# A change to a kernel

A Trainium2 kernel in raw Bass. Each change is traced through the code before it is run; then its result is given, and at the end why.

## The inputs

From the reference program:

~~~python
D_MODEL = 1024
BATCH = 1
SEQ = 512
DEPTH = 1
HEAD_DIM = 64
N_HEADS_SB = 8
N_HEADS_FOX = 8
D_SB = N_HEADS_SB * HEAD_DIM
D_FOX = N_HEADS_FOX * HEAD_DIM
D_MIX = D_SB + D_FOX
D_IN = 3 * D_SB + 3 * D_FOX + N_HEADS_FOX
D_FF = 2816
D_PLE = 256
BLOCK_Q = 128
EPS = 1e-6
FFN_RES_WEIGHT = 0.5
FORGET_BIAS_INIT = 3.0
kernel_name = "hybrid_stickbreak_fox_macaron_block"
_drawn_inputs = setup_inputs
def setup_inputs(seed: int = 0) -> dict:
    key = jax.random.key(seed)
    ks = iter(jax.random.split(key, 32))
    def dense(shape, fan_in):
        return jax.random.normal(next(ks), (DEPTH,) + shape, jnp.float32) * (fan_in ** -0.5)
    def gain(dim):
        return 1.0 + 0.02 * jax.random.normal(next(ks), (DEPTH, dim), jnp.float32)
    inp = {}
    inp["x"] = jax.random.normal(next(ks), (BATCH, SEQ, D_MODEL), jnp.float32)
    inp["p"] = jax.random.normal(next(ks), (DEPTH, BATCH, SEQ, D_PLE), jnp.float32)
    inp["ffn1_pre_g"] = gain(D_MODEL)
    inp["ffn1_w_gate"] = dense((D_MODEL, D_FF), D_MODEL)
    inp["ffn1_w_up"] = dense((D_MODEL, D_FF), D_MODEL)
    inp["ffn1_w_down"] = dense((D_FF, D_MODEL), D_FF)
    inp["ffn1_post_g"] = gain(D_MODEL)
    inp["mix_pre_g"] = gain(D_MODEL)
    inp["w_in"] = dense((D_MODEL, D_IN), D_MODEL)
    inp["b_forget"] = FORGET_BIAS_INIT + 0.5 * jax.random.normal(next(ks), (DEPTH, N_HEADS_FOX), jnp.float32)
    inp["sb_group_g"] = gain(D_SB)
    inp["fox_group_g"] = gain(D_FOX)
    inp["w_out"] = dense((D_MIX, D_MODEL), D_MIX)
    inp["mix_post_g"] = gain(D_MODEL)
    inp["ffn2_pre_g"] = gain(D_MODEL)
    inp["ffn2_w_gate"] = dense((D_MODEL, D_FF), D_MODEL)
    inp["ffn2_w_up"] = dense((D_MODEL, D_FF), D_MODEL)
    inp["ffn2_w_down"] = dense((D_FF, D_MODEL), D_FF)
    inp["ffn2_post_g"] = gain(D_MODEL)
    inp["ple_pre_g"] = gain(D_MODEL)
    inp["w_ple_gate"] = dense((D_MODEL, D_MODEL), D_MODEL)
    inp["w_ple_proj"] = dense((D_PLE, D_MODEL), D_PLE)
    inp["ple_post_g"] = gain(D_MODEL)
    return inp
def setup_inputs(seed=0):
    import zlib
    import numpy as np
    out = dict(_drawn_inputs(seed))
    spreads = {}
    factors = {'ffn1_pre_g': 3.938,
     'ffn1_post_g': 5.565,
     'mix_pre_g': 3.333,
     'sb_group_g': 23.919,
     'fox_group_g': 24.442,
     'mix_post_g': 12.32,
     'ffn2_pre_g': 24.019,
     'ffn2_post_g': 37.685,
     'ple_pre_g': 33.9,
     'ple_post_g': 24.111}
    for name, (base, spread) in spreads.items():
        noise = np.random.default_rng([zlib.crc32(name.encode()), seed]).standard_normal(out[name].shape)
        drawn = base * np.exp(spread * noise) if base else spread * noise
        out[name] = __import__('jax').numpy.asarray(drawn.astype(out[name].dtype))
    for name, factor in factors.items():
        out[name] = (out[name] * factor).astype(out[name].dtype)
    return out
~~~

## The kernel

This version passes the check below. Parts that the changes do not touch are left out, as marked.

~~~python
import concourse.bass as bass
from concourse import mybir
from contextlib import ExitStack
P = 128
SEQ = 512
D = 1024
DC = D // P
FF = 2816
FC = FF // P
HEADS = 8
HD = 64
TILES = HEADS // 2
D_PLE = 256
TB = SEQ // P
EPS = 1e-6
MASKED = -1e30
GAINS = [("ffn1_pre_g", 8), ("ffn1_post_g", 8), ("mix_pre_g", 8), ("sb_group_g", 4), ("fox_group_g", 4),
# ... lines 18 to 38 left out
U_UP = [0, UP_UNITS + DOWN_UNITS + TILES * TILE_UNITS + OUT_UNITS]
U_DOWN = [u + UP_UNITS for u in U_UP]
U_MIX = U_DOWN[0] + DOWN_UNITS
U_OUT = U_MIX + TILES * TILE_UNITS
U_PAIR = U_OUT + PARTS
UNITS = U_DOWN[1] + DOWN_UNITS
MIX_PAIRS = [(0, 1), (2, 5), (3, 4)]
MIX_FIRST = [(0, 0), (0, 1), (1, 0), (1, 1), (0, 2), (1, 2), (2, 0), (2, 1), (3, 0), (2, 2), (3, 2), (3, 1)]
MIX_BANK = [5, 6, 7, 0, 1, 4]
Z_AT = {0: (0, 0, 512), 1: (1, 0, 384), 3: (1, 384, 128), 2: (2, 0, 256)}
# ... lines 49 to 57 stand in the diff
XT_BANK = [1, 2, 3, 0] * 2
LAST_COLS = [slice(0, 256), slice(256, 512)]
LAST_BANK = 4
N_FFN1_PRE, N_FFN1_POST, N_MIX_PRE, N_SB, N_FOX, N_MIX_POST, N_FFN2_PRE, N_FFN2_POST, N_PLE_PRE = range(9)
SQ_AT = [0, 8, 16, 24, 28, 32, 40, 48, 56, 64]
def build(nc, t, out):
    f32, f32r = mybir.dt.float32, mybir.dt.float32r
    ALU, ACT, AX = mybir.AluOpType, mybir.ActivationFunctionType, mybir.AxisListType.X
    MUL, ADD, SUB, MAX, MIN = ALU.mult, ALU.add, ALU.subtract, ALU.max, ALU.min
    def ds(start, size):
        return bass.ds(start, size)
    with ExitStack() as ctx:
# ... lines 70 to 73 left out
        def plain(ap):
            return ap.bitcast(f32)
        xT = sb("xT", [P, DC, SEQ])
        xg = sb("xg", [P, 2, DC, SEQ], f32r)
        big = sb("big", [P, 2 * FC, SEQ], f32r)
# ... lines 79 to 81 left out
        acc = sb("acc", [P, 2, SEQ])
        sq = sb("sq", [P, 2, SEQ])
        rms = sb("rms", [P, 2, SEQ])
# ... lines 85 to 88 left out
        f4 = sb("f4", [P, SEQ], f32r)
# ... lines 90 to 93 left out
        ident_r, tri_r, full_r, mask_sb, mask_fx = (const_r[:, i, :] for i in range(5))
        H = [big[:, 0:FC, :], big[:, FC:2 * FC, :]]
        halves = [slice(HD * hh, HD * hh + HD) for hh in range(2)]
        others = halves[::-1]
        k_low, q_aug, k_aug, k_twice, q_both, qf_both = ([big[:, 2 * i + hh, :] for hh in range(2)] for i in range(6))
# ... lines 99 to 106 left out
        sp_r = [wide[:, i, :] for i in range(2)]
# ... lines 108 to 110 left out
        gu = [scratch[:, i * SEQ:(i + 1) * SEQ] for i in range(4)]
        y_low = scratch[:, 2048:4096].rearrange("p (c n) -> p c n", n=SEQ)
# ... lines 113 to 116 left out
        pT = [scratch[:, 4096 + i * SEQ:4096 + (i + 1) * SEQ] for i in range(2)]
        e_tok = [w_raw[:, i, :] for i in range(TB)] + [scratch[:, 4096 + i * SEQ:4096 + (i + 1) * SEQ] for i in range(TB)]
# ... lines 119 to 121 left out
        el = scratch[:, 3072:4352]
        spf = scratch[:, 4352:5632]
# ... lines 124 to 129 left out
        bank = [ctx.enter_context(nc.psum_tensor(f"bank{i}", [P, SEQ], f32)) for i in range(8)]
        Z, O_BANK, G_BANK, L_BANKS, T_BANK = bank[0:3], bank[3], bank[4], [bank[5], bank[6]], bank[7]
# ... lines 132 to 149 left out
        hold_ready, qk_hi, qk_lo, v_t, v_hi, v_lo = map(sem, (
            "hold_ready", "qk_hi", "qk_lo", "v_t", "v_hi", "v_lo"))
        z_done, absz, exp_z, lnz, sp_full, sp_hi, sp_lo, tri_done, a_exp, a_hi, a_lo = map(sem, (
# ... lines 153 to 155 left out
        o_done, o_added, o_hi, o_out = sem("o_done"), sem("o_added"), sem("o_hi"), sem("o_out")
        o_half, k_doubled = sem("o_half"), sem("k_doubled")
        fx_doubled = [sem(f"fx_doubled{hh}") for hh in range(2)]
        part_hi, part_lo = sem("part_hi"), sem("part_lo")
# ... lines 160 to 172 left out
        def _(sp):
# ... lines 174 to 184 left out
            def load_unit(u, slot, src, k, size=4 * P):
                if not isinstance(u, int) or u >= SLOTS:
                    sp.wait_ge(w_lo, u - SLOTS + 1)
                dst = w_raw[:, slot, 0:size].rearrange("p (k n) -> p k n", k=k)
                sp.dma_start(dst, src).then_inc(raw_loaded[slot], 16)
# ... lines 190 to 259 left out
            def double_k(tile):
                for hh in range(2):
                    sp.wait_ge(qk_hi, 8 * tile + 2 * hh + 2)
                    sp.dma_start(plain(k_twice[hh][others[hh], :]), plain(k_twice[hh][halves[hh], :])).then_inc(k_doubled, 16)
            def double_fx(tile):
                if tile == 0:
                    sp.wait_ge(pad_zero, 10)
                    sp.wait_ge(f_act, 6)
                for hh in range(2):
                    hd = 2 * tile + hh
                    sp.wait_ge(qk_hi, 8 * tile + 2 * hh + 6)
                    first = HD * (1 - hh)
                    sp.dma_start(plain(kf_twice[hh][others[hh], :]), plain(kf_twice[hh][halves[hh], :])).then_inc(fx_doubled[hh], 16)
                    sp.dma_start(plain(q_aug[hh][halves[hh], :]), plain(qf_both[hh][halves[hh], :])).then_inc(fx_doubled[hh], 16)
                    sp.dma_start(plain(q_aug[hh][first:first + 2, :]), plain(f4[hd:hd + 33:32, :])).then_inc(fx_doubled[hh], 16)
                    sp.dma_start(plain(k_aug[hh][first + 32:first + 34, :]),
                                 plain(f4[64 + hd:64 + hd + 33:32, :])).then_inc(fx_doubled[hh], 16)
# ... lines 277 to 294 stand in the diff
                load_unit(u, u % SLOTS, w_out[:, TILES - 1:TILES, c], 1, 2 * P)
                for q in range(2):
                    load_unit(u + 1 + q, (u + 1 + q) % SLOTS, w_out[:, TILES + 2 * q:TILES + 2 * q + 2, c], 2)
# ... lines 298 to 308 left out
            for i, c in enumerate(LAST_COLS):
                sp.wait_ge(out_ready, 2 * TB + i)
                sp.dma_start(out[0, SEQ - P:SEQ, 512 + c.start:512 + c.stop], sig[3][:, c]).then_inc(out_stored[3], 16)
# ... lines 312 to 314 left out
        def _(pool):
# ... lines 316 to 327 left out
            pool.memset(plain(f4[:, :]), 0.0).then_inc(consts, 1)
# ... lines 329 to 337 left out
            def add_squares(n, chunks=DC):
# ... lines 339 to 342 left out
                for k in range(chunks):
# ... lines 344 to 347 left out
                    pool.tensor_tensor(acc[:, 0, :], acc[:, 0, :], sq[:, k % 2, :], ADD).then_inc(added, 1)
# ... lines 349 to 351 left out
            for hh in range(2):
                first = HD * (1 - hh)
                low, high = (slice(first + 32 * i, first + 32 * i + 32) for i in range(2))
                for block, value in ((k_low[hh][others[hh], :], 0.0), (q_aug[hh][low, :], 0.0), (k_aug[hh][low, :], 1.0),
# ... lines 356 to 358 left out
                    pool.memset(plain(block), value).then_inc(pad_zero, 1)
                    done += 1
            pool.wait_ge(pad_zero, 10)
            for p in range(2):
                pool.memset(plain(wf_r[p]), 0.0).then_inc(wf_zero, 1)
# ... lines 364 to 371 left out
        def _(act):
            def split_hi(u, slot, after=None):
# ... lines 374 to 381 left out
                act.activation(w_slot(0, slot, 0, 4 * P), w_raw[:, slot, :], ACT.Copy).then_inc(w_hi, 1)
# ... lines 383 to 394 left out
            def factor(n, slot, s_bank, count):
                act.wait_ge(summed, n + 1)
                act.activation(rms[:, slot, :], s_bank[:, :], ACT.Ln, bias=eps_col[:, :], scale=1.0 / count).then_inc(ln_done, 1)
                act.wait_ge(ln_done, n + 1)
                act.activation(rms[:, slot, :], rms[:, slot, :], ACT.Exp, scale=-0.5).then_inc(rms_ready, 1)
            def prep(stage, n, gain, used, between=None):
# ... lines 401 to 403 left out
                for k in range(DC):
                    act.wait_ge(x_ready, DC * stage + k + 1)
                    act.activation(xg[:, 0, k, :], xT[:, k, :], ACT.Copy, scale=gains[:, g + k:g + k + 1]).then_inc(xg_hi, 1)
# ... lines 407 to 409 left out
            def up(f, pre_bank):
                n = N_FFN1_PRE if f == 0 else N_FFN2_PRE
                def step(s, first=False, p_copy=False):
                    for j in range(EARLY if first else 0, STEP_UNITS):
                        ahead(U_UP[f], s, STEP_UNITS, j)
                        if p_copy and j == 5:
                            for c in range(2):
                                act.wait_ge(p_t, c + 1)
                                act.activation(pT[c], bank[6 + c][:, :], ACT.Copy).then_inc(p_copied, 1)
# ... lines 419 to 424 left out
                    for a in range(2):
                        at = 2 * s + (2 * STEPS * f + a + 1)
                        act.wait_ge(h_f, at)
                        act.activation(H[0][:, ds(2 * s + a, 1), :], gu[2 + a].unsqueeze(1), ACT.Copy).then_inc(h_hi_s, 1)
# ... lines 429 to 432 left out
            def split_ple(i, slot, used):
                act.wait_ge(w_used, used)
                act.wait_ge(ple_loaded[slot], 8 * (i - slot) + 16)
                act.activation(w_ple[0][:, ds(i, 1), :], ple_raw[slot].unsqueeze(1), ACT.Copy).then_inc(ple_hi, 1)
            def down(f):
# ... lines 438 to 448 left out
                if f == 1:
                    act.wait_ge(p_copied, 2)
                    act.wait_ge(w_used, U_DOWN[1])
                    for c in range(2):
                        act.activation(pT_r[0][:, c, :], pT[c], ACT.Copy).then_inc(p_hi, 1)
# ... lines 454 to 479 left out
            def qk_split(tile, kind):
                first = isinstance(tile, int) and tile == 0
                act.wait_ge(hold_ready, (2, 4)[kind] if first else 6 * tile + 3 * kind + 2)
                q, k, cq = ((q_both, k_twice, 0), (qf_both, kf_twice, 3))[kind]
                for hh in range(2):
                    act.activation(q[hh][halves[hh], :], hold[halves[hh], cq, :], ACT.Copy).then_inc(qk_hi, 1)
                    act.activation(k[hh][halves[hh], :], hold[halves[hh], cq + 1, :], ACT.Copy).then_inc(qk_hi, 1)
# ... lines 487 to 492 stand in the diff
                    if j == EARLY:
                        act.wait_ge(wf_zero, 2)
                        act.wait_ge(wf_loaded, 16)
                        act.activation(wf_r[0].rearrange("p a (k n) -> p (a k) n", n=P)[:, :, 0:HEADS], wf_raw,
                                       ACT.Copy).then_inc(wf_hi, 1)
                factor(N_MIX_PRE, 0, bank[2], D)
                qk_split(0, 0)
                act.wait_ge(f4_ready, 1)
                act.wait_ge(b_loaded, 16)
                act.activation(fa, fz, ACT.Abs, bias=b_col[:, :]).then_inc(f_act, 1)
                act.wait_ge(f_act, 1)
                act.activation(fa, fa, ACT.Exp, scale=-1.0).then_inc(f_act, 1)
                act.wait_ge(f_act, 2)
                act.activation(fa, fa, ACT.Ln, bias=1.0).then_inc(f_act, 1)
                ahead(U_MIX, 0, TILE_UNITS, 9)
                act.wait_ge(f_step, 4)
                act.activation(f4[0:HEADS, :], fl, ACT.Copy).then_inc(f_act, 1)
                act.wait_ge(f_act, 4)
                act.activation(f4[64:64 + HEADS, :], plain(f4[0:HEADS, :]), ACT.Copy, scale=-1.0).then_inc(f_act, 1)
                qk_split(0, 1)
                act.wait_ge(f_step, 5)
# ... lines 514 to 519 stand in the diff
                    def unit(x):
                        if more:
                            ahead(U_MIX + TILE_UNITS, j, TILE_UNITS, 6 * hh + x)
                        elif x % 2 == 0:
                            for r, b in zip(PART_AT[hh][x // 2], PART_BANKS[hh][x // 2]):
# ... lines 525 to 542 stand in the diff
                        first = 512 * lb + at
                        act.wait_ge(neg_max, 4 * hd + (1, 3, 3, 4)[i])
                        act.activation(pr[:, first:first + w], src, ACT.Exp, bias=stat[:, 0, b:b + 1],
                                       accum_out=stat[:, 1, b:b + 1]).then_inc(p_exp, 1)
# ... lines 547 to 551 left out
                    unit(0)
                    unit(1)
                    act.wait_ge(tri_done, hd + 1)
                    for b in range(3):
                        c = slice(512 * b, 512 * b + Z_W[b])
                        act.activation(el[:, c], Z[b][:, 0:Z_W[b]], ACT.Exp).then_inc(a_exp, 1)
                        act.wait_ge(a_exp, 3 * hd + b + 2)
                        act.activation(sp_r[0][:, c], el[:, c], ACT.Copy).then_inc(a_hi, 1)
                    softmax_exp(3, 1)
                    unit(2)
                    unit(3)
                    if hh == 1 and more:
                        qk_split(j + 1, 0)
                    def out_copy(kind):
                        act.wait_ge(o_done, 2 * hd + kind + 2)
                        act.activation(o_sum[halves[hh], kind, :], O_BANK[halves[0], :], ACT.Copy).then_inc(o_half, 1)
                    def out_hi(kind, gain):
                        if hh == 0:
                            return
                        act.wait_ge(o_added, 2 * hd + kind + 2)
                        g = gains[:, ds(GAIN_AT[gain] + j, 1)]
                        act.activation(oT[0][:, ds(j + 4 * kind, 1), :], o_sum[:, kind, :].unsqueeze(1), ACT.Copy,
                                       scale=g).then_inc(o_hi, 1)
                        act.wait_ge(added, SQ_AT[N_SB] + 2 * j + kind)
                        act.activation(o_sq, o_sum[:, kind, :], ACT.Square).then_inc(squared, 1)
                    out_copy(0)
                    for b in range(3):
                        c = slice(512 * b, 512 * b + Z_W[b])
# ... lines 580 to 592 stand in the diff
            def early(base, stride):
                def between(k):
                    if k >= 2:
                        ahead(base, 0, stride, k - 2)
# ... lines 597 to 600 left out
                for j in FIRST_AHEAD[k]:
                    ahead(U_UP[0], 0, STEP_UNITS, j)
            prep(0, N_FFN1_PRE, "ffn1_pre_g", None, first_units)
            up(0, bank[7])
# ... lines 605 to 611 stand in the diff
            for i in range(DC // 2):
                base = U_PAIR + PAIR_UNITS * i
                ahead(base, 0, 0, 0)
                ahead(base, 0, 0, 1)
# ... lines 616 to 626 left out
            def e_copy(r):
                act.wait_ge(e_done, r + 1)
                half, b = divmod(r, TB)
                act.activation(e_tok[TB * half + b], bank[PROJ_BANK[r]][:, :], ACT.Copy).then_inc(e_copied, 1)
# ... lines 631 to 640 left out
            act.activation(cols[:, 0, :], bank[0][:, 0:TB], ACT.Ln, bias=eps_col[:, :], scale=1.0 / D).then_inc(pre_ln, 1)
            act.wait_ge(pre_ln, 1)
            act.activation(cols[:, 0, :], cols[:, 0, :], ACT.Exp, scale=-0.5).then_inc(pre_ready, 1)
# ... lines 644 to 647 left out
            for b in range(TB):
                last = b == TB - 1
                def sigmoid(r, c=slice(0, SEQ), done=0):
# ... lines 651 to 653 left out
                    act.activation(sig[r % 4][:, c], gate_bank(r, c)[:, c], ACT.Sigmoid,
                                   scale=cols[:, 0, b:b + 1]).then_inc(sig_done, 1)
# ... lines 656 to 674 left out
                act.activation(cols[:, 3, b:b + 1], cols[:, 3, b:b + 1], ACT.Ln, bias=eps_col[:, :], scale=1.0 / D).then_inc(post_ln, 1)
                act.wait_ge(post_ln, b + 1)
                act.activation(cols[:, 3, b:b + 1], cols[:, 3, b:b + 1], ACT.Exp, scale=-0.5).then_inc(post_ready, 1)
        @block.vector
        def _(dve):
            def lo_of(at, slot):
                dve.wait_ge(w_hi, at)
                dve.tensor_tensor(w_slot(1, slot, 0, 4 * P), w_raw[:, slot, :], plain(w_slot(0, slot, 0, 4 * P)),
                                  SUB).then_inc(w_lo, 1)
# ... lines 684 to 692 left out
            def add(n_zero, at, slot=0, src=None, par=0):
# ... lines 694 to 697 left out
                dve.tensor_tensor(acc[:, slot, :], acc[:, slot, :], sq[:, par, :] if src is None else src, ADD).then_inc(added, 1)
            def low(stage, k, gain):
                g = GAIN_AT[gain]
                dve.wait_ge(xg_hi, DC * stage + k + 1)
                dve.scalar_tensor_tensor(xg[:, 1, k, :], xT[:, k, :], gains[:, g + k:g + k + 1],
                                         plain(xg[:, 0, k, :]), MUL, SUB).then_inc(xg_lo, 1)
            def into_x(stage, n, gain, source, pre_gain, between=None):
                g = GAIN_AT[gain]
                dve.wait_ge(rms_ready, n + 1)
                for m in range(DC):
# ... lines 708 to 716 left out
                    dve.tensor_tensor(xT[:, m, :], xT[:, m, :], tmp, ADD).then_inc(x_ready, 1)
# ... lines 718 to 730 left out
            def up(f):
                n = N_FFN1_PRE if f == 0 else N_FFN2_PRE
                def step(s, st, first=False):
# ... lines 734 to 749 left out
                    for a in range(2):
                        at = 2 * s + (2 * STEPS * f + a + 1)
                        dve.wait_ge(h_hi_s, at)
                        dve.tensor_tensor(H[1][:, ds(2 * s + a, 1), :], gu[2 + a].unsqueeze(1),
                                          plain(H[0][:, ds(2 * s + a, 1), :]), SUB).then_inc(h_lo_s, 1)
# ... lines 755 to 758 left out
            def ple_lo_row(i, slot):
                dve.wait_ge(ple_hi, i + 1)
                dve.tensor_tensor(w_ple[1][:, ds(i, 1), :], ple_raw[slot].unsqueeze(1), plain(w_ple[0][:, ds(i, 1), :]),
                                  SUB).then_inc(ple_lo, 1)
            def down(f):
# ... lines 764 to 767 left out
                if f == 1:
                    for c in range(2):
                        dve.wait_ge(p_hi, c + 1)
                        dve.tensor_tensor(pT_r[1][:, c, :], pT[c], plain(pT_r[0][:, c, :]), SUB).then_inc(p_lo, 1)
# ... lines 772 to 794 left out
            def hold_tile_column(c, src):
                scale = HD ** -0.5 if c in (0, 3) else 1.0
                dve.scalar_tensor_tensor(hold[:, c, :], src, scale, rms[:, 0, :], MUL, MUL).then_inc(hold_ready, 1)
            def qk_split(tile, kind):
                q, k, low, cq = ((q_both, k_twice, k_low, 0), (qf_both, kf_twice, k_aug, 3))[kind]
                for hh in range(2):
                    dve.wait_ge(qk_hi, 8 * tile + (4 * kind + 2 * hh + 1))
                    dve.tensor_tensor(q[hh][others[hh], :], hold[halves[hh], cq, :], plain(q[hh][halves[hh], :]),
                                      SUB).then_inc(qk_lo, 1)
                    dve.wait_ge(qk_hi, 8 * tile + (4 * kind + 2 * hh + 2))
                    dve.tensor_tensor(low[hh][halves[hh], :], hold[halves[hh], cq + 1, :], plain(k[hh][halves[hh], :]),
                                      SUB).then_inc(qk_lo, 1)
            def v_split(tile, kind):
# ... lines 808 to 813 stand in the diff
                    if j == EARLY:
                        dve.wait_ge(wf_hi, 1)
                        cols = [w.rearrange("p a (k n) -> p (a k) n", n=P)[:, :, 0:HEADS] for w in wf_r]
                        dve.tensor_tensor(cols[1], wf_raw, plain(cols[0]), SUB).then_inc(wf_lo, 1)
# ... lines 818 to 826 left out
                qk_split(0, 0)
# ... lines 828 to 831 left out
                dve.tensor_scalar(fz, fz, b_col[:, :], 0.0, ADD, MIN).then_inc(f_step, 1)
                dve.wait_ge(f_step, 2)
                dve.tensor_tensor(fz, fz, fa, SUB).then_inc(f_step, 1)
                dve.wait_ge(f_step, 3)
                dve.tensor_tensor_scan(fl, scan_ones, fz, 0.0, MUL, ADD).then_inc(f_step, 1)
# ... lines 837 to 839 left out
                dve.tensor_tensor(f4[32:32 + HEADS, :], fl, plain(f4[0:HEADS, :]), SUB).then_inc(f_step, 1)
                ahead(U_MIX, 0, TILE_UNITS, 9)
                hold_pair(1)
# ... lines 843 to 848 stand in the diff
                    def unit(x):
                        if more:
                            ahead(U_MIX + TILE_UNITS, j, TILE_UNITS, 6 * hh + x)
                        elif x % 2 == 0:
                            for r, b in zip(PART_AT[hh][x // 2], PART_BANKS[hh][x // 2]):
                                dve.wait_ge(part_hi, r + 1)
                                dve.tensor_tensor(xg[:, 1, r, :], bank[b][:, :], plain(xg[:, 0, r, :]), SUB).then_inc(part_lo, 1)
                                ahead(U_OUT, 0, 0, r)
                    def project_out(g):
# ... lines 858 to 871 stand in the diff
                    project_out(0)
                    dve.wait_ge(l_done, 3 * hd + 1)
                    softmax_max(3)
                    dve.wait_ge(l_done, 3 * hd + 2)
                    softmax_max(2)
                    softmax_max(0)
                    def normalise(i, b):
                        lb, at, w = L_AT[b]
                        c = slice(512 * lb + at, 512 * lb + at + w)
                        dve.wait_ge(p_exp, 4 * hd + i + 1)
                        dve.reciprocal(stat[:, 2, b:b + 1], stat[:, 1, b:b + 1]).then_inc(rcp, 1)
                        dve.wait_ge(rcp, 4 * hd + i + 1)
# ... lines 884 to 889 left out
                    unit(0)
                    unit(1)
                    dve.wait_ge(l_done, 3 * hd + 3)
                    softmax_max(1)
                    for b in range(3):
                        c = slice(512 * b, 512 * b + Z_W[b])
                        dve.wait_ge(a_hi, 3 * hd + b + 1)
                        dve.tensor_tensor(sp_r[1][:, c], el[:, c], plain(sp_r[0][:, c]), SUB).then_inc(a_lo, 1)
                    normalise(3, 1)
                    unit(2)
                    project_out(1)
                    unit(3)
                    if hh == 1 and more:
                        qk_split(j + 1, 0)
                    def out_sum(kind):
                        dve.wait_ge(o_half, 2 * hd + kind + 1)
                        dve.tensor_tensor(o_sum[halves[hh], kind, :], O_BANK[halves[1], :], o_sum[halves[hh], kind, :],
                                          ADD).then_inc(o_added, 1)
                    def out_lo(kind, gain):
                        if hh == 0:
                            return
                        dve.wait_ge(o_hi, 2 * j + kind + 1)
                        dve.scalar_tensor_tensor(oT[1][:, ds(j + 4 * kind, 1), :].squeeze(1), o_sum[:, kind, :],
                                                 gains[:, ds(GAIN_AT[gain] + j, 1)],
                                                 plain(oT[0][:, ds(j + 4 * kind, 1), :].squeeze(1)), MUL, SUB).then_inc(o_out, 1)
                        add(N_FOX + 1, SQ_AT[N_SB] + 2 * j + kind, slot=kind, src=o_sq)
                    out_sum(0)
                    for b in range(3):
                        c = slice(512 * b, 512 * b + Z_W[b])
# ... lines 919 to 932 stand in the diff
            for k in range(DC + 1):
                if k < DC:
                    dve.wait_ge(x_t, k + 1)
# ... lines 936 to 953 left out
            dve.sem_inc(o_added, 1)
            with dve.Fori(0, TILES - 1) as j:
                mixer_tile(j, True)
            mixer_tile(TILES - 1, False)
            for i in range(DC // 2):
# ... lines 959 to 976 left out
                for a in range(2):
# ... lines 978 to 983 left out
                    dve.tensor_tensor(y_sb[:, 2 * i + a, :], gu[2 * a], gu[2 * a + 1], ADD).then_inc(y_out, 1)
# ... lines 985 to 995 left out
            for b in range(TB):
# ... lines 997 to 1007 left out
                def finish(r, c=slice(0, SEQ)):
                    dve.scalar_tensor_tensor(sig[r % 4][:, c], sig[r % 4][:, c], cols[:, 3, b:b + 1], bank[XT_BANK[r]][:, c],
                                             MUL, ADD).then_inc(out_ready, 1)
                gated(2 * b)
                gained(2 * b)
                if last:
# ... lines 1014 to 1026 left out
                    dve.tensor_tensor(cols[:, 3, b:b + 1], cols[:, 2, b:b + 1], stat[:, 0, 1:2], ADD).then_inc(post_sum, 1)
                    gained(r, LAST_COLS[1])
                else:
# ... lines 1030 to 1032 left out
                    dve.tensor_tensor(cols[:, 3, b:b + 1], cols[:, 1, b:b + 1], cols[:, 2, b:b + 1], ADD).then_inc(post_sum, 1)
# ... lines 1034 to 1041 left out
        def _(pe):
# ... lines 1043 to 1116 left out
            def down(f):
                n = N_FFN1_POST if f == 0 else N_FFN2_POST
                def unit(u, slot, chunk, half, start=False, stop=False):
                    pe.wait_ge(w_lo, u + 1)
                    pe.wait_ge(h_lo_s, 2 * STEPS * f + 1 + chunk)
                    hid = [x[:, ds(chunk, 1), :].squeeze(1) for x in H]
                    for mm in range(4):
                        last = blocks(bank[(4 * half + mm + 4) % 8][:, :], slot, P * mm, hid[0], hid[1], start, stop)
                        if stop and mm < 3:
                            last.then_inc(y_done, 1)
                    last.then_inc(w_used, 1)
                if f == 1:
                    pe.wait_ge(p_copied, 2)
                for j in range(4):
# ... lines 1131 to 1133 left out
                    unit(U_DOWN[f] + j, j, c, half, start=c == 0)
                with pe.Fori(1, BODY_STEPS) as s:
                    for j in range(4):
                        unit(U_DOWN[f] + j + 4 * s, j, 2 * s + j % 2, j // 2)
                for j in range(TAIL_UNITS):
                    half, c = divmod(j, 2 * TAIL_STEPS)
                    u = U_DOWN[f] + 4 * BODY_STEPS + j
                    unit(u, u % SLOTS, 2 * BODY_STEPS + c, half, stop=c == 2 * TAIL_STEPS - 1)
                pe.wait_ge(y_copied, 4 * f + 1)
                sum_rows(n, bank[4])
            def mixer_start():
                started = set()
                pe.wait_ge(y_copied, 4)
                for j, (kp, cp) in enumerate(MIX_FIRST):
# ... lines 1148 to 1166 left out
                    if j == 8:
# ... lines 1168 to 1170 left out
                        wf = [w.rearrange("p a (k n) -> p (a k) n", n=P) for w in wf_r]
                        for k in range(DC):
                            last = product(bank[3][:, :], wf[0][:, k, :], wf[1][:, k, :], xg[:, 0, k, :], xg[:, 1, k, :],
                                           k == 0, k == DC - 1)
# ... lines 1175 to 1180 stand in the diff
                    last = pe.transpose(b[:, s * P:(s + 1) * P], hold[:, c, s * P:(s + 1) * P], ident[:, :])
                last.then_inc(v_t, 1)
            def mixer_tile(j, more):
                for hh in range(2):
                    hd = 2 * j + hh
                    def project(g, halves=(0, 1)):
                        if not more:
# ... lines 1188 to 1198 left out
                    def parts(x):
                        if more:
                            return
                        for r, b in zip(PART_AT[hh][x], PART_BANKS[hh][x]):
                            pe.wait_ge(w_lo, U_OUT + r + 1)
                            if b == 7:
                                pe.wait_ge(v_lo, 2 * TILES)
                            if b == 0:
# ... lines 1207 to 1232 stand in the diff
                        dst = lbank[:, at:at + w]
                        pe.matmul(dst, qf_both[hh][:, b * P:(b + 1) * P], kf_twice[hh][:, 0:w], start=at == 0, stop=False,
                                  skip_group_check=True)
                        pe.matmul(dst, q_aug[hh][:, b * P:(b + 1) * P], k_aug[hh][:, 0:w], start=False, stop=False,
                                  skip_group_check=True)
                        return pe.matmul(lbank[:, at + b * P:at + (b + 1) * P], ident_r, mask_fx, start=False, stop=True,
                                         skip_group_check=True)
                    def first_logits():
                        pe.wait_ge(qk_lo, 8 * j + 6 + 2 * hh)
# ... lines 1242 to 1245 left out
                    if not more and hh == 1:
# ... lines 1247 to 1249 left out
                    if more or hh == 0:
                        first_logits()
                    if hh == 0:
                        pe.wait_ge(hold_ready, 6 * j + 6)
                        pe.wait_ge(o_added, 2 * hd + 1)
                        v_transpose(0)
                        v_transpose(1)
                    pe.wait_ge(sp_lo, 3 * hd + 3)
                    for c in range(TB):
                        b, at, w = Z_AT[c]
                        for jc in range(c, TB):
                            jb, jat, jw = Z_AT[jc]
                            off = at + (jc - c) * P
                            lhs = tri_r if jc == c else full_r
                            for part in range(2):
                                last = pe.matmul(Z[b][:, off:off + jw], lhs, sp_r[part][:, 512 * jb + jat:512 * jb + jat + jw],
                                                 start=False, stop=(jc == TB - 1 and part == 1), skip_group_check=True)
                    last.then_inc(tri_done, 1)
                    pe.wait_ge(p_exp, 4 * hd + 1)
# ... lines 1269 to 1271 left out
                    def weigh(kind, a):
                        for c in range(TB):
                            b, at, w = Z_AT[c]
                            first = 512 * b + at
                            v = v_cols[kind][:, (2 * c + hh) * P:(2 * c + hh + 1) * P]
                            for part in range(2):
                                last = pe.matmul(O_BANK[:, c * P:SEQ], v, a[part][:, first:first + w], start=c == 0 and part == 0,
                                                 stop=c == TB - 1 and part == 1, skip_group_check=True)
                        last.then_inc(o_done, 1)
                    pe.wait_ge(a_lo, 3 * hd + 3)
                    pe.wait_ge(o_added, 2 * hd + 1)
# ... lines 1283 to 1288 stand in the diff
                        if tbank is T_BANK and not more:
                            pe.wait_ge(part_lo, T_PART[hh])
                        for c in Z_BANKS[b]:
                            _, at, w = Z_AT[c]
                            for q in range(c, TB):
                                lb, lat, _ = L_AT[q]
# ... lines 1295 to 1297 left out
                        last.then_inc(pt_done, 1)
                    project(2)
                    parts(2)
# ... lines 1301 to 1306 stand in the diff
            pe.transpose(bank[7][:, 0:rows], gains_in[0:rows, :], ident[0:rows, 0:rows]).then_inc(gains_t, 1)
            x_in_transpose(0)
            pe.wait_ge(const_hi, 1)
# ... lines 1310 to 1313 left out
            pe.sem_inc(o_done, 1)
            with pe.Fori(0, TILES - 1) as j:
                mixer_tile(j, True)
            mixer_tile(TILES - 1, False)
            pe.wait_ge(part_lo, PARTS)
            for i in range(DC // 2):
                base = U_PAIR + PAIR_UNITS * i
                banks = bank[4 * (i % 2):4 * (i % 2) + 4]
                if i == 0:
                    pe.wait_ge(o_out, 2 * TILES - 1)
# ... lines 1324 to 1328 left out
                for a in range(2):
                    for part in range(2):
                        pe.matmul(banks[a][:, :], ident_r, xg[:, part, 2 * i + a, :], start=part == 0, stop=False,
                                  skip_group_check=True)
                    last = blocks(banks[a][:, :], base % SLOTS, P * a, oT[0][:, TILES - 1, :], oT[1][:, TILES - 1, :],
                                  False, True)
                last.then_inc(w_used, 1)
                if i == 0:
                    pe.wait_ge(o_out, 2 * TILES)
                for q in range(2):
                    pe.wait_ge(w_lo, base + 2 + q)
                    for a, kk in ((0, 0), (0, 1), (1, 0), (1, 1)):
                        k = 2 * q + kk
                        last = blocks(banks[2 + a][:, :], (base + 1 + q) % SLOTS, 2 * P * kk + P * a,
                                      oT[0][:, TILES + k, :], oT[1][:, TILES + k, :], k == 0, k == TILES - 1)
                        if a == 0 and k == TILES - 1:
# ... lines 1345 to 1355 left out
            for r in range(2 * TB):
                half, b = divmod(r, TB)
                tok = slice(b * P, (b + 1) * P)
# ... lines 1359 to 1421 left out
~~~

## The check

Each version is built for the chip and then run in the instruction-level simulator with its race detector on. The run must end, and the outputs must be finite and agree with the reference within bounds. A version can fail by a data race, a semaphore race, a deadlock, NaN or inf, wrong values, a read of memory that it has not written, or a refusal by the build. The simulator fills memory that was never written with NaN and refuses most reads of bytes that still belong to an earlier tile.

## Change 1, to the kernel above

~~~diff
--- before.py
+++ after.py
@@ -49,9 +49,10 @@
 Z_BANKS = [[0], [1, 3], [2]]
 Z_W = [512, 512, 256]
 Z_COLS = sum(Z_W)
-PART_BANKS = [[(4,), (7, 4), (1,)], [(7,), (4, 0), (1,)]]
+PART_BANKS = [[(4,), (7, 4), (4,)], [(7,), (4, 0), (1,)]]
 PART_AT = [[(0,), (1, 2), (3,)], [(4,), (5, 6), (7,)]]
 T_PART = [2, 5]
+BANK4_FREE = {2: 1, 3: 3, 5: 4}
 L_AT = {3: (0, 0, 512), 2: (1, 0, 384), 0: (1, 384, 128), 1: (2, 0, 256)}
 PROJ_BANK = [5, 6, 7, 4] * 2
 GATE_BANK = [4, 5, 6, 7] * 2
@@ -277,18 +278,18 @@
             for tile in range(1, TILES):
                 for j in range(TILE_UNITS):
                     c, kh = divmod(j, 2)
-                    if j == (5 if tile == 1 else 6):
+                    if j == 5:
                         double_k(tile - 1)
-                    if j == (6 if tile == 1 else 8):
+                    if j == (6 if tile == 1 else 5):
                         double_fx(tile - 1)
                     load_unit(U_MIX + TILE_UNITS * tile + j, j % SLOTS,
                               w_in[:, 4 * kh:4 * kh + 4, 512 * c + tile * P:512 * c + tile * P + P], 4)
             w_out = t["w_out"][0].rearrange("(k p) n -> p k n", p=P)
             for r in range(PARTS):
-                if r == 6:
+                if r == 5:
                     double_k(TILES - 1)
+                    double_fx(TILES - 1)
                 load_unit(U_OUT + r, r % SLOTS, w_out[:, 0:TILES - 1, P * r:P * (r + 1)], TILES - 1, (TILES - 1) * P)
-            double_fx(TILES - 1)
             for i in range(DC // 2):
                 u = U_PAIR + PAIR_UNITS * i
                 c = slice(2 * P * i, 2 * P * (i + 1))
@@ -487,6 +488,19 @@
             def v_split(tile, kind):
                 act.wait_ge(v_t, 2 * tile + kind + 1)
                 act.activation(v_r[kind][:, :, :, 0, :], v_source(kind), ACT.Copy).then_inc(v_hi, 1)
+            def softplus(hd):
+                for b in range(3):
+                    e = el[:, 512 * b:512 * b + Z_W[b]]
+                    act.wait_ge(z_done, 3 * hd + b + 1)
+                    act.activation(e, Z[b][:, 0:Z_W[b]], ACT.Abs).then_inc(absz, 1)
+                    act.wait_ge(absz, 3 * hd + b + 1)
+                    act.activation(e, e, ACT.Exp, scale=-1.0).then_inc(exp_z, 1)
+                    act.wait_ge(exp_z, 3 * hd + b + 1)
+                    act.activation(e, e, ACT.Ln, bias=1.0).then_inc(lnz, 1)
+                for b in range(3):
+                    c = slice(512 * b, 512 * b + Z_W[b])
+                    act.wait_ge(sp_full, 3 * hd + b + 1)
+                    act.activation(sp_r[0][:, c], spf[:, c], ACT.Copy).then_inc(sp_hi, 1)
             def mixer_start():
                 for j in range(EARLY, 9):
                     ahead(U_MIX, 0, TILE_UNITS, j)
@@ -514,6 +528,8 @@
                 act.activation(f4[96:96 + HEADS, :], plain(f4[32:32 + HEADS, :]), ACT.Copy, scale=-1.0).then_inc(f_act, 1)
                 ahead(U_MIX, 0, TILE_UNITS, 10)
                 ahead(U_MIX, 0, TILE_UNITS, 11)
+                act.sem_inc(a_exp, 1)
+                softplus(0)
             def mixer_tile(j, more):
                 for hh in range(2):
                     hd = 2 * j + hh
@@ -525,18 +541,6 @@
                                 act.wait_ge(w_used, U_OUT + r + 1)
                                 act.activation(xg[:, 0, r, :], bank[b][:, :], ACT.Copy).then_inc(part_hi, 1)
                                 ahead(U_OUT, 0, 0, r)
-                    for b in range(3):
-                        e = el[:, 512 * b:512 * b + Z_W[b]]
-                        act.wait_ge(z_done, 3 * hd + b + 1)
-                        act.activation(e, Z[b][:, 0:Z_W[b]], ACT.Abs).then_inc(absz, 1)
-                        act.wait_ge(absz, 3 * hd + b + 1)
-                        act.activation(e, e, ACT.Exp, scale=-1.0).then_inc(exp_z, 1)
-                        act.wait_ge(exp_z, 3 * hd + b + 1)
-                        act.activation(e, e, ACT.Ln, bias=1.0).then_inc(lnz, 1)
-                    for b in range(3):
-                        c = slice(512 * b, 512 * b + Z_W[b])
-                        act.wait_ge(sp_full, 3 * hd + b + 1)
-                        act.activation(sp_r[0][:, c], spf[:, c], ACT.Copy).then_inc(sp_hi, 1)
                     def softmax_exp(i, b):
                         lb, at, w = L_AT[b]
                         src = L_BANKS[lb % 2][:, at:at + w]
@@ -580,13 +584,21 @@
                         act.wait_ge(pt_done, 3 * hd + b + 1)
                         act.activation(pt_r[0][:, c], PT_BANKS[b][:, 0:Z_W[b]],
                                        ACT.Copy).then_inc(pt_hi, 1)
-                    out_hi(0, "sb_group_g")
-                    unit(4)
-                    unit(5)
-                    if hh == 1 and more:
-                        qk_split(j + 1, 1)
-                    out_copy(1)
-                    out_hi(1, "fox_group_g")
+                    if hh == 0:
+                        softplus(hd + 1)
+                        unit(4)
+                        unit(5)
+                        out_copy(1)
+                    else:
+                        if more:
+                            qk_split(j + 1, 1)
+                        unit(4)
+                        out_hi(0, "sb_group_g")
+                        unit(5)
+                        out_copy(1)
+                        if more:
+                            softplus(hd + 1)
+                        out_hi(1, "fox_group_g")
             act.wait_ge(consts, CONSTS)
             act.activation(const_r[:, :, :], const_in, ACT.Copy).then_inc(const_hi, 1)
             act.wait_ge(gains_ready, 1)
@@ -605,7 +617,6 @@
             down(0)
             prep(1, N_MIX_PRE, "mix_pre_g", U_DOWN[0], early(U_MIX, TILE_UNITS))
             mixer_start()
-            act.sem_inc(a_exp, 1)
             with act.Fori(0, TILES - 1) as j:
                 mixer_tile(j, True)
             mixer_tile(TILES - 1, False)
@@ -808,6 +819,15 @@
                 dve.wait_ge(v_hi, 2 * tile + kind + 1)
                 dve.tensor_tensor(v_r[kind][:, :, :, 1, :], v_source(kind), plain(v_r[kind][:, :, :, 0, :]),
                                   SUB).then_inc(v_lo, 1)
+            def softplus(hd, b):
+                c = slice(512 * b, 512 * b + Z_W[b])
+                dve.wait_ge(lnz, 3 * hd + b + 1)
+                dve.scalar_tensor_tensor(spf[:, c], Z[b][:, 0:Z_W[b]], 0.0, el[:, c], MAX, ADD).then_inc(sp_full, 1)
+            def softplus_lo(hd):
+                for b in range(3):
+                    c = slice(512 * b, 512 * b + Z_W[b])
+                    dve.wait_ge(sp_hi, 3 * hd + b + 1)
+                    dve.tensor_tensor(sp_r[1][:, c], spf[:, c], plain(sp_r[0][:, c]), SUB).then_inc(sp_lo, 1)
             def mixer_start():
                 for j in range(EARLY, 9):
                     ahead(U_MIX, 0, TILE_UNITS, j)
@@ -843,6 +863,9 @@
                 qk_split(0, 1)
                 ahead(U_MIX, 0, TILE_UNITS, 10)
                 ahead(U_MIX, 0, TILE_UNITS, 11)
+                for b in range(3):
+                    softplus(0, b)
+                softplus_lo(0)
             def mixer_tile(j, more):
                 for hh in range(2):
                     hd = 2 * j + hh
@@ -858,14 +881,6 @@
                         if more:
                             dve.wait_ge(w_used, U_MIX + TILE_UNITS + 6 * hh + 2 * g + 2 + TILE_UNITS * j)
                             hold_tile_column(3 * hh + g, G_BANK[:, :])
-                    for b in range(3):
-                        c = slice(512 * b, 512 * b + Z_W[b])
-                        dve.wait_ge(lnz, 3 * hd + b + 1)
-                        dve.scalar_tensor_tensor(spf[:, c], Z[b][:, 0:Z_W[b]], 0.0, el[:, c], MAX, ADD).then_inc(sp_full, 1)
-                    for b in range(3):
-                        c = slice(512 * b, 512 * b + Z_W[b])
-                        dve.wait_ge(sp_hi, 3 * hd + b + 1)
-                        dve.tensor_tensor(sp_r[1][:, c], spf[:, c], plain(sp_r[0][:, c]), SUB).then_inc(sp_lo, 1)
                     def softmax_max(b):
                         lb, at, w = L_AT[b]
                         dve.reduce_max(stat[:, 0, b:b + 1], L_BANKS[lb % 2][:, at:at + w], AX, negate=True).then_inc(neg_max, 1)
@@ -919,14 +934,28 @@
                         dve.wait_ge(pt_hi, 3 * hd + b + 1)
                         dve.tensor_tensor(pt_r[1][:, c], PT_BANKS[b][:, 0:Z_W[b]],
                                           plain(pt_r[0][:, c]), SUB).then_inc(pt_lo, 1)
-                    out_lo(0, "sb_group_g")
-                    unit(4)
-                    project_out(2)
-                    unit(5)
-                    if hh == 1 and more:
-                        qk_split(j + 1, 1)
-                    out_sum(1)
-                    out_lo(1, "fox_group_g")
+                    if hh == 0:
+                        softplus(hd + 1, 0)
+                        softplus(hd + 1, 1)
+                        project_out(2)
+                        softplus(hd + 1, 2)
+                        softplus_lo(hd + 1)
+                        unit(4)
+                        unit(5)
+                        out_sum(1)
+                    else:
+                        if more:
+                            qk_split(j + 1, 1)
+                        unit(4)
+                        project_out(2)
+                        out_lo(0, "sb_group_g")
+                        unit(5)
+                        out_sum(1)
+                        if more:
+                            for b in range(3):
+                                softplus(hd + 1, b)
+                            softplus_lo(hd + 1)
+                        out_lo(1, "fox_group_g")
             first = GAINS[0][1]
             dve.wait_ge(gains_t, 1)
             dve.tensor_copy(gains[:, 0:first], bank[7][:, 0:first]).then_inc(gains_ready, 1)
@@ -1175,6 +1204,20 @@
                         last.then_inc(f_done, 1)
                 pe.wait_ge(f4_ready, 1)
                 pe.wait_ge(hold_ready, 4)
+                first_scores(0, 0)
+            def first_scores(tile, hh):
+                pe.wait_ge(k_doubled, 32 * tile + 32)
+                pe.wait_ge(qk_lo, 8 * tile + 2 + 2 * hh)
+                pe.wait_ge(a_exp, 6 * tile + 3 * hh + 1)
+                for b in range(3):
+                    for c in Z_BANKS[b]:
+                        _, at, w = Z_AT[c]
+                        dst = Z[b][:, at:at + w]
+                        for k in (k_twice, k_low):
+                            pe.matmul(dst, k[hh][:, c * P:(c + 1) * P], q_both[hh][:, c * P:SEQ],
+                                      start=at == 0 and k is k_twice, stop=False, skip_group_check=True)
+                        last = pe.matmul(Z[b][:, at:at + P], ident_r, mask_sb, start=False, stop=True, skip_group_check=True)
+                    last.then_inc(z_done, 1)
             def v_transpose(kind):
                 c, b = ((2, T_BANK), (5, O_BANK))[kind]
                 for s in range(TB):
@@ -1207,26 +1250,12 @@
                                 pe.wait_ge(a_exp, 3 * hd + 2)
                             if b == 4 and r == 0:
                                 pe.wait_ge(hold_ready, 6 * TILES)
-                            if b == 4 and r:
-                                pe.wait_ge(part_lo, r - 1)
+                            if r in BANK4_FREE:
+                                pe.wait_ge(part_lo, BANK4_FREE[r])
                             for k in range(TILES - 1):
                                 last = blocks(bank[b][:, :], (U_OUT + r) % SLOTS, P * k, oT[0][:, k, :], oT[1][:, k, :],
                                               k == 0, k == TILES - 2)
                             last.then_inc(w_used, 1)
-                    pe.wait_ge(k_doubled, 32 * j + 32)
-                    pe.wait_ge(qk_lo, 8 * j + 2 + 2 * hh)
-                    pe.wait_ge(a_exp, 3 * hd + 1)
-                    if not more and hh == 1:
-                        pe.wait_ge(part_lo, PART_AT[1][0][0])
-                    for b in range(3):
-                        for c in Z_BANKS[b]:
-                            _, at, w = Z_AT[c]
-                            dst = Z[b][:, at:at + w]
-                            for k in (k_twice, k_low):
-                                pe.matmul(dst, k[hh][:, c * P:(c + 1) * P], q_both[hh][:, c * P:SEQ],
-                                          start=at == 0 and k is k_twice, stop=False, skip_group_check=True)
-                            last = pe.matmul(Z[b][:, at:at + P], ident_r, mask_sb, start=False, stop=True, skip_group_check=True)
-                        last.then_inc(z_done, 1)
                     def logits(b):
                         lb, at, w = L_AT[b]
                         lbank = L_BANKS[lb % 2]
@@ -1283,6 +1312,8 @@
                     if hh == 0:
                         pe.wait_ge(v_lo, 2 * j + 2)
                     weigh(0, sp_r)
+                    if hh == 0:
+                        first_scores(j, 1)
                     pe.wait_ge(p_scaled, 4 * hd + 4)
                     for b in range(3):
                         tbank = PT_BANKS[b]
@@ -1301,6 +1332,8 @@
                     pe.wait_ge(pt_lo, 3 * hd + 3)
                     pe.wait_ge(o_added, 2 * hd + 2)
                     weigh(1, pt_r)
+                    if hh == 1 and more:
+                        first_scores(j + 1, 0)
             pe.wait_ge(consts, CONSTS)
             pe.wait_ge(first_gains_loaded, 16)
             rows = GAINS[0][1]
~~~

### Trace

1. The diff, hunk by hunk.
 - Constants: part 3 moves from bank 1 to bank 4; new `BANK4_FREE = {2: 1, 3: 3, 5: 4}`.
 - SP: `double_k` at j == 5 for every tile; `double_fx` at j == 6 for tile 1 and at j == 5 later; for the last tile both run at r == 5 instead of r == 6 and after the loop.
 - ACT: `softplus(hd)` factored out (el, spf, sp_r[0], Z). It runs in `mixer_start`, after the pt copies in hh 0, and late in hh 1. `sem_inc(a_exp)` moves before the first call. `qk_split(j + 1, 1)`, `out_hi` and units 4, 5 are reordered.
 - DVE: `softplus` and `softplus_lo` likewise; `project_out(2)`, `out_lo` and the units are reordered.
 - PE: `first_scores` is factored out and called in `mixer_start`, after `weigh(0, sp_r)` in hh 0, and after `weigh(1, pt_r)` in hh 1. The wait `part_lo, PART_AT[1][0][0]` goes.

2. Parts and banks. Part to bank is now 0:4, 1:7, 2:4, 3:4, 4:7, 5:4, 6:0, 7:1. Bank 4 carries 0, 2, 3, 5. Part 2 waits part_lo 1 (part 0 drained), part 3 waits 3 (part 2 drained), part 5 waits 4 (part 3 drained). Part 0 keeps `hold_ready, 6 * TILES`. The removed wait for part_lo 4 guarded bank 1 while part 3 lived there; no part before 6 now uses a Z bank. Part 6 keeps `a_exp, 3 * hd + 2` = 23, which is one seed, 21 for heads 0 to 6 and Z[0] of head 7. All correct.

3. Can part 3's wait for 3 block? DVE drains parts 1 and 2 in `unit(2)`, ahead of the new softplus calls, and PE reaches `parts(2)` after the PT transposes. It closes. Part 3 is drained in `unit(4)`, after softplus(7), whose scores PE issued before `parts(2)`.

4. Z reuse in hh 0. `first_scores(j, 1)` waits a_exp 6j + 4. After head 2j the count is 1 + 3(2j + 1) = 6j + 4, so all three Exp reads are done. DVE's Z reads precede them, since ACT waited `sp_full` and DVE's sp_lo gates the tri products. For `first_scores(j + 1, 0)` the wait is 6j + 7, the count after head 2j + 1. Both match the old `3 * hd + 1`.

5. Does anything strike Z between these scores and the tri products that continue the groups with start=False? Between them PE runs, among others, PT, `project(2)`, `parts(2)`, `weigh(1)`, the next head's logits and, for an hh 0 head, `v_transpose`. The printed destinations are banks 3, 4, 5, 6 and 7. `PT_BANKS` is left out. It cannot include bank 1, since the old part 3 wrote bank 1 right after PT with no pt_lo wait, nor bank 0, since part 6 precedes PT there with a part_lo wait only for T_BANK. Bank 2 is not excluded by a printed line; nothing points to it.

6. SBUF reuse by the earlier softplus.
 - sp_r: ACT writes sp_r[0] for head hd + 1 after sp_full, from lnz, from z_done, from matmuls PE issued after `weigh(0, sp_r)`. The Trainium skill's TensorE page states that matmuls complete in program order, so z_done implies that weigh has finished. DVE's sp_r[1] write hangs on the same chain.
 - el: the last reader is DVE's a_lo; PE waited `a_lo, 3 * hd + 3` before weigh.
 - spf: DVE waited sp_hi of the previous head before its own sp_lo, and PE waited `sp_lo, 3 * hd + 3` before it issued the scores that the new lnz follows, so both readers are done.
 - Longer lives: el and spf now overlap the out stages, and sp_r the pt stage. The definitions of pt_r, pr and o_sq are left out; if pt_r shared `wide` rows 0 and 1 this would clash. No printed line says so.

7. How far ahead do units run? Down units use slots 0 to 3 with `+ 4 * s`, so SLOTS is 4. Old `project_out(0)` waits for units 12 and 13 to be used before `unit(0)`, and `ahead(U_OUT, 0, 0, r)` follows part r, so `ahead` at index u prepares a later unit, at least u + 2. Under u + 2, hh 0's third projection needs tile units 4 and 5, prepared by `unit(2)` and `unit(3)`. Moving `project_out(2)` before `unit(4)` is therefore safe, and both come earlier on ACT too.

8. Start of the mixer. PE waits k_doubled 32. SP issues `double_k(0)` after load j = 4, which waits w_lo U_MIX + 13, so unit 12, prepared by `ahead(..., 10)` at the latest. ACT and DVE both run that before softplus(0). ACT's `sem_inc(a_exp, 1)` also comes before its z_done wait. `double_fx(0)` needs unit 13, from `ahead(..., 11)` at the latest, again before softplus, and f_act 6 is the f4[96] copy. `hold_ready, 4` still precedes the scores. No cycle.

9. Middle trip, tile 0 to 1. `first_scores(1, 0)` needs k_doubled 64, qk_lo 10, a_exp 7. SP at tile 2 reaches `double_k(1)` after load j = 4, which waits w_lo U_MIX + 25: unit 24, prepared by hh 1 `unit(4)` at the latest. Is `unit(4)` behind anything needing these scores? ACT runs `qk_split(1, 1)` then `unit(4)`; the softplus comes later. DVE runs qk_split then `unit(4)`. Neither depends on them.
 `double_fx(1)` follows at once and waits qk_hi 16, the last copy of `qk_split(1, 1)`, already before `unit(4)`. Load j = 5 then wants unit 25, from `unit(5)` at the latest. It drains.

10. Last trip. At r == 5 the earlier load r = 4 waited w_lo U_OUT + 1, supplied by tile 2's `unit(4)` at the latest. `double_k(3)` gives k_doubled 128 for `first_scores(3, 0)`; `double_fx(3)` waits qk_hi 32 from `qk_split(3, 1)`. Part 5's load is late but is only split by `ahead` at r = 1. Fine.

11. The moved `qk_split(j + 1, 1)`. It waits hold_ready 6j + 11: six for tile 0, then hh 0's three and hh 1's first two columns. `project_out(1)` on DVE precedes. It overwrites qf_both and kf_twice after pt_done of hh 1, which PE issues after p_scaled 4hd + 4 and so after every logit. DVE and SP follow through qk_hi. q_both, k_twice and k_low are overwritten after ACT consumed z_done of head 2j + 1, so the early scores are complete.

12. Out stage. In hh 1 ACT runs out_hi(0), out_copy(1), softplus, out_hi(1); DVE runs out_lo(0), out_sum(1), softplus, out_lo(1). out_hi(0) waits o_added from the earlier out_sum(0). out_hi(1) waits added 24 + 2j + 1, given by out_lo(0). Softplus between them needs scores that PE issues after `weigh(1)`, which needs o_added 2hd + 2 and pt_lo, both earlier. In hh 0, out_copy(1) needs `weigh(1)`, independent of softplus. No cycle.

13. Remaining counts: absz, exp_z, lnz, sp_full, sp_hi, sp_lo and z_done still get three per head in head order, eight heads each, from one engine. After tile 3 hh 1 neither scores nor softplus are issued, on all three engines alike. Operand shapes and engines are unchanged.

14. Weighing. No fault appears in the printed lines. The riskiest new access is the sp_r[0] overwrite for the next head, closed by `first_scores(j, 1)` standing after `weigh(0, sp_r)`. The riskiest wait is k_doubled at a tile's end, closed by the preparing unit, `unit(4)` at the latest, standing before softplus. The residual risk is aliasing in the omitted buffer definitions. The forecast is a pass.

Verdict before the run: it passes the check (chance of passing: 81 in 100).

### Result

The version failed with a data race.

~~~text
RaceCondition: Single-core race (core 0)
READ(big) without proper synchronization with prior op WRITE(big) which is Activation instruction #489, but this READ is only synchronized with Activation instructions through #488.
Prior Instruction I-1354 : ACT Activation out=[dt.float32r@big_set:R[Activation_tmp_1352][[22528, 128], [1, 512]]] in=[dt.float32@sq_set:[[1024, 128], [1, 512]], 0, dt.float32@gains_set:R[Activation_tmp_1344][[64, 128], [1, 1]], 0] func=ActivationFunctionType.Copy  update:S[o_hi]++1
Current Instruction I-5318 :  PE Matmult out=[dt.float32@bank4_set:[[512, 128], [1, 512]]] in=[dt.float32r@big_set+10240:[[22528, 128], [1, 512]], dt.float32r@w_r_set+256:[[4096, 128], [1, 128]]] start_tensor_calc=False stop_tensor_calc=False tile_size=(128, 128) tile_position=(0, 0) 
~~~

## Trying a fix

The prior write, Activation #489, is `out_hi(0, ...)`: it updates `o_hi` and reads `o_sum[:, 0, :]`. The reader is part 0: bank 4, weight column 256, so k = 2 of `oT[0]`, the row written by tile 2. PE is synchronized only through Activation #488. Part 0 waits for `w_lo, U_OUT + 1`, likely supplied by tile 2's hh 1 `unit(2)`, and for `hold_ready, 6 * TILES`, supplied by `project_out(2)`. `out_hi(0)` and `out_lo(0)` preceded `project_out(2)`; the change puts them after, so neither wait covers them. `oT[1]` has the same gap. `out_lo` gives one `o_out` per kind: tile 2, kind 0 is number 5 = 2 * TILES - 3. One PE wait there covers both writers and later parts, and keeps the new order.

~~~diff
--- before.py
+++ after.py
@@ -1251,4 +1251,5 @@
                             if b == 4 and r == 0:
                                 pe.wait_ge(hold_ready, 6 * TILES)
+                                pe.wait_ge(o_out, 2 * TILES - 3)
                             if r in BANK4_FREE:
                                 pe.wait_ge(part_lo, BANK4_FREE[r])
~~~

The fifth `o_out` follows DVE's `out_lo(0)` of tile 2, which waited for `o_hi`, so both rows are written before part 0. Parts 1 to 7 follow on PE. Neither `out_hi(0)` nor `out_lo(0)` depends on part 0, so no cycle arises, and later increments follow on DVE. The three loop trips ran up to this read; a second fault could still hide in the last tile, in bank 4's reuse or left-out lines. Chance of passing: 88 in 100.

The patched version passed the check.

The run confirms that the wait for the fifth `o_out` removes the reported race and that no deadlock or second fault follows in the simulator; the patched version was not run on a chip. The patch cures the fault. It holds the whole of part 0, including k = 0 and 1, behind tile 2's `out_lo(0)`, and PE's later instructions with it. The source of `w_lo` remains the cause's guess at left-out lines.

## Why change 1 failed

The deciding rule, from the message and the Trainium skill's architecture page, is that engines are ordered only by semaphores and that unsynced access to the same memory is a real hazard.

Before the change, `hold_ready, 6 * TILES` protected part 0 through a third engine: DVE ran `out_lo(0)`, which waits for `o_hi`, before `project_out(2)` gave count 24. After the change, a chip could multiply stale oT.

The trace in hindsight. Step 2 failed: "Part 0 keeps `hold_ready, 6 * TILES`", closed as "All correct". It assumed that an unchanged count still proves the same things, and considered only the banks, never part 0's operands.

Step 12 noted the new order, "out_hi(0), out_copy(1), softplus, out_hi(1)", but tested it only for cycles and never asked who reads oT. Step 7 weighed only unit preparation, for hh 0's `project_out(2)` moving before `unit(4)`; hh 1's `project_out(2)`, which moved ahead of `out_lo(0)`, went untested.

The printed lines were enough to suspect this, though not to settle it: the place of the `parts(0)` call is left out, and after tile 3's `o_added, 2 * hd + 1` or `sp_lo` wait part 0 would have been covered. No printed PE wait before part 0 names `o_out`; the printed `o_out` waits guard only the later pair stage.

Step 14 therefore ranked the wrong access as riskiest. The counts in steps 8 to 11 that the printed lines allow to be recomputed hold.

To carry over. When an engine's instructions are reordered, take each semaphore increment that moved ahead of another read or write and check whether any waiter on it relied on that access having come earlier, including through a third engine's wait.
